# A change to a kernel

A Trainium2 kernel in raw Bass. Each change is traced through the code before it is run; then its result is given, and at the end why.

## The inputs

From the reference program:

~~~python
D_MODEL = 1024
BATCH = 1
SEQ = 256
DEPTH = 2
GRID_W = 64
CTX_LEN = 256
HEAD_DIM = 64
MIX_WIDTH = D_MODEL
A_HEADS = MIX_WIDTH // (2 * HEAD_DIM)
A_WIDTH = A_HEADS * HEAD_DIM
DECAY_LORA = 64
ICLR_LORA = 64
GATE_LORA = 128
B_HEADS = MIX_WIDTH // (2 * HEAD_DIM)
B_KV_HEADS = 2
WINDOW = 128
BLOCK = 128
C_HEADS = MIX_WIDTH // (2 * HEAD_DIM)
NA_KH = 8
NA_KW = 16
NA_QC = 16
NA_KC = 32
D_HEADS = MIX_WIDTH // (2 * HEAD_DIM)
D_KV_HEADS = 2
D_FF = 4 * D_MODEL
ROPE_BASE = 10000.0
NORM_EPS = 1e-6
GN_EPS = 64e-5
NEG_INF = -1e30
ATTN_SCALE = HEAD_DIM ** -0.5
N_EVEN = (DEPTH + 1) // 2
N_ODD = DEPTH // 2
A_IN = 3 * A_WIDTH + 2 * DECAY_LORA + 2 * ICLR_LORA + GATE_LORA
B_IN = (B_HEADS + 2 * B_KV_HEADS) * HEAD_DIM
C_IN = 3 * C_HEADS * HEAD_DIM
D_IN = (D_HEADS + 2 * D_KV_HEADS) * HEAD_DIM
EVEN_IN = A_IN + B_IN
ODD_IN = C_IN + D_IN
DEPTH_2 = 1
NSA_HEADS = 8
NSA_KV_GROUPS = 2
NSA_GROUP = NSA_HEADS // NSA_KV_GROUPS
NSA_HEAD_DIM = 64
ROPE_THETA = 500000.0
def setup_inputs(seed=0):
    out = dict(first_inputs(seed))
    for name, value in second_inputs(seed + 1).items():
        if name != "x":
            out[name + "_2"] = value
    return out
def setup_inputs(seed=0):
    import zlib
    import numpy as np
    out = dict(_drawn_inputs(seed))
    spreads = {}
    factors = {'a_w2': 8.0,
     'a_a0': 4.377,
     'a_gn_w': 3.195,
     'a_gn_b': 6.48,
     'b_sink': 8.0,
     'd_q_gain': 8.0,
     'd_k_gain': 8.0,
     'norm_mix_w_2': 4.207,
     'cmp_pe_k_2': 64.0,
     'cmp_pe_v_2': 64.0,
     'ret_gn_w_2': 8.0,
     'norm_ffn_w_2': 13.117,
     'ffn_conv_b_2': 26.881,
     'norm_final_w_2': 7.788,
     'c_rpb': 3.006}
    for name, (base, spread) in spreads.items():
        noise = np.random.default_rng([zlib.crc32(name.encode()), seed]).standard_normal(out[name].shape)
        drawn = base * np.exp(spread * noise) if base else spread * noise
        out[name] = jnp.asarray(drawn.astype(out[name].dtype))
    for name, factor in factors.items():
        out[name] = (out[name] * factor).astype(out[name].dtype)
    return out
~~~

## The kernel

This version passes the check below. Parts that the changes do not touch are left out, as marked.

~~~python
def program(nc, I, C, out):
    import math
    import concourse.bass as bass
    from concourse import mybir
    from contextlib import ExitStack
    F32, F32R = mybir.dt.float32, mybir.dt.float32r
    ALU = mybir.AluOpType
    ACT = mybir.ActivationFunctionType
    AX = mybir.AxisListType
    MUL, ADD, SUB, MAX = ALU.mult, ALU.add, ALU.subtract, ALU.max
    ctx = ExitStack()
    AREA = 53200
    WIN = []
    with ExitStack() as under:
        for i in range(AREA // 2048):
            WIN.append(under.enter_context(nc.sbuf_tensor(f"window{i}", [128, 2048], F32R)))
    arena = ctx.enter_context(nc.sbuf_tensor("arena", [128, AREA], F32))
    extra = ctx.enter_context(nc.sbuf_tensor("extra", [128, 3584], F32))
# ... lines 19 to 26 left out
        def add(self, fn, after=(), compute=True, place=None):
# ... lines 28 to 42 left out
        def last(self):
            return None if self.tail is None else (self, self.tail)
    PE, VE, SC, GP, SP = Queue("pe", False), Queue("ve", True), Queue("sc", True), Queue("gp", True), Queue("sp", False)
    ENG = [PE, VE, SC, GP]
    def done():
        return [q.last() for q in ENG if q.last() is not None]
    def barrier():
        t = done()
        for q in ENG:
            q.owed = [x for x in t if x[0] is not q] + q.owed
    n_sem = [0]
    def new_sem():
        n_sem[0] += 1
        return ctx.enter_context(nc.semaphore(f"s_d{n_sem[0]}"))
    def load(q, pairs, after=()):
        s = new_sem()
        for i, (dst, src) in enumerate(pairs):
            q.add(lambda e, dst=dst, src=src: e.dma_start(dst, src).then_inc(s, 16) and None,
                  after if i == 0 else (), compute=False)
        return ("dma", s, 16 * len(pairs))
    top = [0]
    def sb(*shape):
        n = 1
        for x in shape:
            n *= x
        a = arena[:, top[0]:top[0] + n]
        top[0] += n
        assert top[0] <= AREA, top[0]
        if len(shape) == 2:
            a = a.rearrange("p (a b) -> p a b", a=shape[0])
        elif len(shape) == 3:
            a = a.rearrange("p (a b c) -> p a b c", a=shape[0], b=shape[1])
        return a
    def sb_aligned(*shape):
        top[0] = (top[0] + 2047) // 2048 * 2048
        return sb(*shape)
    def rr(a, dt=None):
        c = a.offset % AREA
        span = sum((n - 1) * step for step, n in list(a.ap)[1:])
        assert c // 2048 == (c + span) // 2048 < len(WIN), (c, span)
        w = WIN[c // 2048][:, :]
        if dt is not None:
            w = w.bitcast(dt)
        ap = [list(x) for x in a.ap]
        ap[0][0] = w.ap[0][0]
        return bass.AP(tensor=w.tensor, offset=(a.offset // AREA) * 2048 + c % 2048, ap=ap)
    class Pair:
        def __init__(self, hi, lo):
            self.hi, self.lo = hi, lo
    idle = [(b, ()) for b in banks]
    def take():
        assert idle, "no bank"
        return idle.pop(0)
    def give(b, *t):
        idle.append((b, t))
    def mm(o, l, r, start=True, stop=True, after=(), skip=False):
        return PE.add(lambda e: e.matmul(o, l, r, start=start, stop=stop, skip_group_check=skip), after)
    def tr(o, i, idn, after=()):
        return PE.add(lambda e: e.transpose(o, i, idn), after)
    def act(o, i, f, after=(), **k):
        return SC.add(lambda e: e.activation(o, i, f, **k), after)
    def tt(o, a, b, op, after=(), q=VE):
        return q.add(lambda e: e.tensor_tensor(o, a, b, op), after)
    def ts(o, a, s1, s2, op0, op1=None, after=(), q=VE):
        if op1 is None:
            return q.add(lambda e: e.tensor_scalar(o, a, s1, None, op0), after)
        return q.add(lambda e: e.tensor_scalar(o, a, s1, s2, op0, op1), after)
    def stt(o, a, s, b, op0, op1, after=(), q=VE):
        return q.add(lambda e: e.scalar_tensor_tensor(out=o, in0=a, scalar=s, in1=b, op0=op0, op1=op1), after)
    def cp(o, i, after=(), q=VE):
        if q is SC:
            return act(o, i, ACT.Copy, after)
        return q.add(lambda e: e.tensor_copy(o, i), after)
    def recip(o, i, after=()):
        return VE.add(lambda e: e.reciprocal(o, i), after)
    def rmax(o, i, after=()):
        return VE.add(lambda e: e.tensor_reduce(o, i, AX.X, MAX), after)
    def zero(o, after=(), q=GP, v=0.0):
        return q.add(lambda e: e.memset(o, v), after)
    flip = [0]
    def ev(o, i, after=()):
        flip[0] ^= 1
        return cp(o, i, after, SC if flip[0] else VE)
    def split(raw, hi, lo, after, q=None):
        t = act(rr(hi), raw, ACT.Copy, after)
        return tt(rr(lo), raw, rr(hi, F32), SUB, [t], q=q or VE)
    xt_at = top[0]
    XT, XH = sb(8, 512), sb(8, 512)
    X = Pair(XH, XT)
# ... lines 132 to 134 left out
    HIGH = [sb(2048) for _ in range(3)]
# ... lines 136 to 139 left out
    GB = sb(2, 1024)
    VC = sb(512)
    MOD = [sb(48, 2), sb(48, 2)]
    DER = sb(8, 8, 2)
# ... lines 144 to 146 left out
    SV = sb(8, 32)
    arow, arow_free = [sb(256), sb(256)], [None, None]
    sel = sb(2)
    tiny = sb(64)
    ident = sb(128)
    bones = sb(128)
    JUNK = extra[:, 2560:3584]
    ring_sem = [new_sem() for _ in range(NSLOT)]
# ... lines 155 to 160 left out
    def wload(parts):
        s = live[ring_at[0] % len(live)]
        ring_at[0] += 1
        for i, (dst, src) in enumerate(parts(RING[s])):
            SP.add(lambda e, dst=dst, src=src, s=s: e.dma_start(dst, src).then_inc(ring_sem[s], 16) and None,
# ... lines 166 to 168 left out
        w.i, w.ap, w.tok, w.high = s, RING[s], ("dma", ring_sem[s], ring_n[s]), None
        return w
    def wfree(w, t):
        ring_free[w.i] = (t,)
        if w.high is not None:
            high_free[w.high] = (t,)
# ... lines 175 to 179 left out
        raw, hi = w.ap[:, 0:n], HIGH[i][:, 0:n]
        sc, ve = early[0] or (None, None)
# ... lines 182 to 184 left out
        w.high, w.tok = i, t
        return hi
    def cols(W, c0, n, k0=0, nk=8, whole=False):
        src = W[k0 * 128:(k0 + nk) * 128, c0:c0 + n].rearrange("(k p) f -> p k f", p=128)
        w = wload(lambda r: [(r[:, 0:nk * n].rearrange("p (k f) -> p k f", k=nk), src)])
        w.v = w.ap[:, 0:nk * n].rearrange("p (k f) -> p k f", k=nk)
        if whole:
            early[0] = (SC.ops[-1], VE.ops[-1]) if VE.ops else None
        else:
            w.v = Pair(part_ways(w, nk * n).rearrange("p (k f) -> p k f", k=nk), w.v)
        w.nk = nk
        return w
    def cols_of(W, pieces, nk=8):
        tot = sum(n for _, n in pieces)
        def parts(r):
# ... lines 200 to 210 left out
    def mm3(o, l, r, start, stop, after=()):
# ... lines 212 to 214 left out
    def fm(w, f0, x, n, after=()):
        b, free = take()
        for k in range(w.nk):
            t = mm3(b[:, 0:n], [a[:, k, f0:f0 + 128] for a in (w.v.hi, w.v.lo)], [a[:, k, 0:n] for a in (x.hi, x.lo)],
                    k == 0, k == w.nk - 1, [w.tok, *free, *after] if k == 0 else ())
        return b, t
    def tm(w, f0, nf, x, tok, after=()):
        b, free = take()
        s = slice(tok * 128, tok * 128 + 128)
        for k in range(w.nk):
            t = mm3(b[:, 0:nf], [a[:, k, s] for a in (x.hi, x.lo)], [a[:, k, f0:f0 + nf] for a in (w.v.hi, w.v.lo)],
                    k == 0, k == w.nk - 1, [w.tok, *free, *after] if k == 0 else ())
        return b, t
    def by_tokens(w, f0, x, ntok, tmp):
        b, t = fm(w, f0, x, ntok * 128)
        t = cp(tmp[:, 0:ntok * 128], b[:, 0:ntok * 128], [t], SC)
        give(b, t)
        b, free = take()
# ... lines 233 to 243 stand in the diff
    def vec(name, ap):
        nonlocal row
        n = ap.shape[0]
        place[name] = (row, n)
        done_ = 0
        while done_ < n:
            m = min(n - done_, 128 - row % 128)
            pairs.append((VR[row // 128][row % 128:row % 128 + m, :], ap[done_:done_ + m, :]))
            row += m
            done_ += m
    def rows(ap):
# ... lines 255 to 263 stand in the diff
        vec(g, I[g][0].rearrange("d (n q) -> (d n) q", q=128))
    vec("a_r_k", I["a_r_k"][0].rearrange("(n a) q -> n (a q)", a=2))
    for g in ("norm_mix_w_2", "norm_ffn_w_2", "ffn_conv_b_2"):
        vec(g, rows(I[g][0]))
    vec("norm_final_w_2", rows(I["norm_final_w_2"]))
# ... lines 269 to 272 left out
    for g in ("d_q_gain", "d_k_gain"):
        place[g] = (row, 1)
        for a in range(2):
            pairs.append((VR[row // 128][row % 128:row % 128 + 1, a * 64:a * 64 + 64], I[g]))
# ... lines 277 to 295 stand in the diff
            b, free = take()
            for k in range(8):
                q = 32 * (k % 4)
                t = mm(b[q:q + 32, 0:256], SV[:, k, :], w.v[:, k, :], k < 4, k >= 4, [w.tok, t_sv, *free] if k == 0 else ())
# ... lines 300 to 307 left out
            bias = col("b_ada" + str(i), 2 * s, 2).unsqueeze(2).to_broadcast([128, 2, 2])
            t = tt(MOD[i][:, 2 * s:2 * s + 2, :], b[:, 0:4].rearrange("p (a s) -> p a s", s=2), bias, ADD, [t])
            give(b, t)
            yield t
    def run(*gens):
        gens = list(gens)
        while gens:
# ... lines 315 to 321 stand in the diff
                going.append(gens.pop(0))
# ... lines 323 to 328 stand in the diff
                yield x
    def gains(i, g, part, d):
        return stt(DER[:, d, :, :], MOD[i][:, part * 8:part * 8 + 8, :], 1.0,
                   col(g + str(i), 0, 8).unsqueeze(2).to_broadcast([128, 8, 2]), ADD, MUL)
    def spread(vecs, dst, after=()):
        for half in range(2):
            b, free = take()
            for j in range(4):
                t = mm(b[:, j * 128:j * 128 + 128], vecs(half * 4 + j).to_broadcast([128, 128]), ident,
                       after=[*after, *free] if j == 0 else ())
            t = ev(dst[:, half * 512:half * 512 + 512], b[:, :], [t])
            give(b, t)
        return t
# ... lines 342 to 349 left out
    def rstd_of(x, n, eps, k, junk, after=()):
# ... lines 351 to 355 left out
    def turn(src, ntok, dst, gain=None, shift=None, after=(), nf=8):
        for k in range(ntok):
            for q in range(0, nf, 4):
# ... lines 359 to 362 left out
                hi, lo = [a[:, q:q + 4, k * 128:k * 128 + 128] for a in (dst.hi, dst.lo)]
# ... lines 364 to 380 left out
    def normed(k, gain, shift, before=None, after=()):
        t = before(k) if before else None
        yield
        t = act(JUNK, H[:, k, :], ACT.Square, [t, *after], accum_out=RS[:, k, 0:1])
        yield
        t = ts(RS[:, k, 1:2], RS[:, k, 0:1], 1.0 / 1024, 1e-6, MUL, ADD, [t])
        t = act(RS[:, k, 1:2], RS[:, k, 1:2], ACT.Sqrt, [t])
# ... lines 388 to 400 stand in the diff
                    t1 = act(o, i, ACT.Identity, [tp, *after], scale=g, bias=shift(q + j, s) if shift else 0.0)
                elif shift:
                    t1 = ts(o, i, g, shift(q + j, s), MUL, ADD, [tp, *after])
# ... lines 404 to 412 stand in the diff
        return [VE.last()]
    def residual(O, after=()):
        def add(k):
            t = VE.add(lambda e: e.tensor_reduce(RS[:, k, 0:1], SSQ[:, k, :], AX.X, ADD), [SC.last()])
# ... lines 417 to 421 left out
    def out_proj(parts, x, ntok, O, after, ready=None, add=False, gate=False):
        for c in range(4):
            bs = [take() for _ in range(ntok)]
            at, tot = 0, sum(p[2] for p in parts)
            for W, k0, nk in parts:
                w = cols(W, c * 256, 256, k0, nk)
                for k in range(nk):
                    for m_ in range(ntok):
                        b, free = bs[m_]
                        s = slice(m_ * 128, m_ * 128 + 128)
                        dep = [w.tok, *free, *after] if k == 0 else []
# ... lines 433 to 453 left out
    def ffn(i, ntok, xr):
# ... lines 455 to 457 left out
        O = sb(ntok, 1024)
        W = I["w_ff2"][i]
        gate = gate_cols(i, "g_post_ff", 5)
        for part in range(32 // nt):
            ready, later = [], []
# ... lines 463 to 487 left out
    def attend(items, after):
        NP, NT = 4, 3
        P = [GB.rearrange("p a b -> p (a b)")[:, i * 512:i * 512 + 512] for i in range(NP)]
# ... lines 491 to 493 left out
        ready, obank = {}, [None]
# ... lines 495 to 521 left out
        def second(i):
            it = items[i]
            b, free = take()
            for x, (c0, kw, _) in enumerate(it["kts"]):
                t = tr(b[0:kw, x * 128:x * 128 + 128], P[i % NP][:, c0:c0 + kw], ident,
                       [ready[i], *free] if x == 0 else ())
            p_free[i % NP] = (t,)
            nk = len(it["kts"])
            kw = max(k for _, k, _ in it["kts"])
            t = act(PT[i % NT][0:kw, 0:nk * 128], b[0:kw, 0:nk * 128], ACT.Copy, [t, *pt_free[i % NT], *(after if i < NT else ())])
            give(b, t)
            ready[i] = t
        def third(i):
# ... lines 535 to 539 left out
            for x, (c0, kw, v) in enumerate(it["kts"]):
                t = mm(b[po:po + 64, oc:oc + 128], v, PT[i % NT][0:kw, x * 128:x * 128 + 128],
                       it["begin"] and x == 0, it["end"] and x == len(it["kts"]) - 1,
                       [ready[i], *free] if x == 0 else ())
            pt_free[i % NT] = (t,)
# ... lines 545 to 557 stand in the diff
        t = mm(b[:, 0:n], R, x, after=[*after, *free])
        t1 = tt(tmp, b[:, 0:n], sin, MUL, [t])
        give(b, t1)
        tt(x, x, cos, MUL)
        for i, o in enumerate(outs or ()):
            s = slice(64 * i, 64 * i + 64)
            t = tt(o[s], x[s], tmp[s], ADD)
        return t if outs else tt(x, x, tmp, ADD)
    def head_sums(x, sq, n, after, scale=None):
        k = {} if scale is None else {"scale": scale}
        t = act(sq, x, ACT.Square, after, **k)
        b, free = take()
        t = mm(b[:, 0:n], bones, sq, after=[t, *free])
        return b, t
    stores = []
    at_x = lambda i: (lambda f, s: DER[:, i, f, s:s + 1], lambda f, s: MOD[i][:, f, s:s + 1])
    tiles = [normed(k, *at_x(0), after=[t_h]) for k in range(4)]
    for n in range(3):
# ... lines 576 to 581 stand in the diff
    m_layer = top[0]
    OT = sb_aligned(8, 512)
    m_out = top[0]
    pA = sb(15, 512)
    m_b = top[0]
    qB, qZ = sb(4, 256), sb(8, 512)
# ... lines 588 to 593 left out
    t_z = zero(qZ, done())
    t_c = load(SC, [(Rx, C["Rax"]), (cosx, C["cosax"]), (sinx, C["sinax"]), (wmask, C["wmask"]),
# ... lines 596 to 598 left out
    W = I["w_in_even"][0]
    xb = xr
    def a_proj():
        for j in range(15):
            if j % 2 == 0:
                w = cols(W, j * 128, min(256, 1920 - j * 128))
            b, t = fm(w, (j % 2) * 128, X, 512)
            if j % 2 or j == 14:
                wfree(w, t)
            o = pA[:, j, :].rearrange("p (s t) -> p s t", s=2)
            i = b[:, :].rearrange("p (s t) -> p s t", s=2)
            t = act(pA[:, j, :], b[:, :], ACT.Identity, [t], scale=mu0[:, j:j + 1])
            stt(o[:, :, 1:256], i[:, :, 0:255], col("a_mu_prev", j), o[:, :, 1:256], MUL, ADD, [t])
            t = stt(o[:, :, 0:255], i[:, :, 1:256], col("a_mu_next", j), o[:, :, 0:255], MUL, ADD)
            give(b, t)
            yield
# ... lines 615 to 628 left out
        t1 = ev(kB[:, g, :], b[:, :], [t])
# ... lines 630 to 634 left out
    t1 = ev(vB, b[:, :].rearrange("p (k f) -> p k f", k=4), [t])
    give(b, t1)
    b, free = take()
# ... lines 638 to 642 left out
    t = cp(snkb, b[:, 0:8], [t])
    give(b, t)
    tmp = sb(256)
    def b_rotate():
# ... lines 647 to 659 stand in the diff
            po, g = 64 * (h % 2), h // 4
            for qt in range(2):
                q = qZ[:, h, qt * 128:qt * 128 + 128]
                items.append(dict(
# ... lines 664 to 667 left out
        for h in (2 * pair, 2 * pair + 1):
            po, g = 64 * (h % 2), h // 4
            for qt in range(2):
                q = qZ[:, h, 256 + qt * 128:256 + qt * 128 + 128]
                items.append(dict(
                    n=256, mms=[(q, kB[:, g, 256:512], 0, 256)],
# ... lines 674 to 680 stand in the diff
    NCH = 4
    del live[1:]
    spare = [(xt_at, xt_at + 8192), (ring_top - 6144, high_top), (h_at, h_at + 4096), (gb_at, gb_at + 2048)]
    def sp(*shape):
# ... lines 685 to 687 left out
        for i, (a0, a1) in enumerate(spare):
# ... lines 689 to 696 left out
    for _ in range(4):
        z = Slot()
        z.P, z.Q, z.T, z.TT, z.LT, z.LK, z.MB, z.MK = [sp(NCH, 128) for _ in range(8)]
        zero(z.P, done())
        z.free = [zero(z.Q)]
# ... lines 702 to 712 left out
    tri, lvl = sp(2, 2, 128), sp(2, 6, 64)
# ... lines 714 to 716 left out
    t_c = load(SC, [(w2s, I["a_w2"][0].rearrange("d l c -> (d l) c")), (a2s, I["a_a2"][0].rearrange("d l c -> (d l) c")),
# ... lines 718 to 722 left out
    v4 = lambda b: b[:, :].rearrange("p (c t) -> p c t", t=128)
    twice = lambda a: a.unsqueeze(2).to_broadcast([128, NCH, 2, 64])
    two = lambda a: a.rearrange("p c (h t) -> p c h t", h=2)
    HV = [(0, 64), (64, 128)]
    def product(l, r, after):
        b, free = take()
        l, r = (x if isinstance(x, list) else [x] for x in (l, r))
        for c in range(NCH):
            for i in range(len(l)):
                t = mm(b[:, c * 128:c * 128 + 128], l[i](c), r[i](c), i == 0, i == len(l) - 1,
                       [*after, *free] if c == 0 and i == 0 else ())
        return b, t
    def turned(src, dst, after):
        b, free = take()
# ... lines 737 to 745 left out
    at_ = lambda m: (lambda c: m[:, c, :])
    def unit(z, p, d, half, prepared):
        ar, be, ka, Vbd, PN = AR[p % 2], BE[p % 2], KA[p % 2], VB[p % 2], PNs[p]
        c0 = half * NCH
        w0, w1 = c0 * 64, c0 * 64 + 256
        arv = ar[d].rearrange("p a (c t) -> p c a t", t=64)[:, c0:c0 + NCH]
        bev, kav, vv = (a[:, c0:c0 + NCH, :] for a in (c8(be[d]), c8(ka[d]), Vbd))
        for h0, h1 in HV:
            cp(z.P[h0:h1, :, h0:h1], bev[h0:h1], [*z.free, *prepared], SC)
# ... lines 755 to 771 stand in the diff
        tt(two(z.TT), two(z.LT), lm(1 - d, 0), MUL)
        t = tt(z.TT, idc, z.TT, SUB)
        yield
        for l in range(1, 6):
# ... lines 776 to 781 left out
            b2, t2 = product(at_(z.P), at_(z.TT), [t])
            if l < 5:
                t1 = tt(z.T, z.T, v4(b), SUB, [t1])
                give(b, t1)
# ... lines 786 to 792 stand in the diff
        yield
        b, t3 = product(at_(z.TT), at_(z.LT), [t2])
        t3 = act(z.P, v4(b), ACT.Copy, [t3], scale=-1.0)
        give(b, t3)
# ... lines 797 to 820 left out
        z.free = [t]
# ... lines 822 to 878 left out
        b, free = take()
# ... lines 880 to 887 left out
        dep = finished
        yacc, tmp = OT[:, p, :], pA[:, p, :]
# ... lines 890 to 912 left out
        b, free = take()
# ... lines 914 to 926 left out
        b, free = take()
# ... lines 928 to 950 left out
    barrier()
# ... lines 952 to 954 left out
    was = done()
    t_h = load_h(was)
    top[0] = m_out
    OP = Pair(sb_aligned(8, 512), OT)
    early[0] = (SC.ops[-1], VE.ops[-1])
    gate_rows(gate, 2, was)
    ready = [[split(OT[:, k, :], OP.hi[:, k, :], OT[:, k, :], was)] for k in range(8)]
    O = sb(4, 1024)
    out_proj([(I["w_out"][0], 0, 8)], OP, 4, O, (), ready, gate=True)
    add = residual(O, [t_h])
    gains(0, "g_pre_ff", 4, 1)
    ff_x = lambda i, d: (lambda f, s: DER[:, d, f, s:s + 1], lambda f, s: MOD[i][:, 24 + f, s:s + 1])
    xr = norm_turn(4, *ff_x(0, 1), add, [t_h, *was])
    barrier()
    top[0] = m_layer
    O = ffn(0, 4, xr)
    gains(1, "g_pre_mix", 1, 2)
    xr = norm_turn(4, lambda f, s: DER[:, 2, f, s:s + 1], lambda f, s: MOD[1][:, f, s:s + 1], residual(O), [PE.last()])
    barrier()
    top[0] = m_layer
    OT = sb_aligned(8, 256)
    m_c = top[0]
    Rx, cosx, sinx, cmask, flipm = sb(128), sb(256), sb(256), sb(256), sb(128)
    t_c = load(SC, [(Rx, C["Rax"]), (cosx, C["cosax"]), (sinx, C["sinax"]), (cmask, C["cmask"]), (flipm, C["flip"])], done())
    bias = sb(2, 8, 256)
    rp = I["c_rpb"]
    pairs = []
# ... lines 982 to 990 left out
    qD, qZ, kD, vD = sb(4, 256), sb(8, 256), sb(2, 512), sb(4, 128)
    zero(qC, done())
    t_z = zero(qZ)
    W = I["w_in_odd"][0]
# ... lines 995 to 1005 left out
        t1 = ev(kD[:, g, :], b[:, :], [t])
# ... lines 1007 to 1011 left out
    t1 = ev(vD, b[:, :].rearrange("p (k f) -> p k f", k=4), [t])
# ... lines 1013 to 1044 left out
    TMP, SQ = [sb(512) for _ in range(2)], [sb(512) for _ in range(2)]
    qg = sb(1)
    ts(qg, col("d_q_gain"), 0.125, None, MUL)
    def d_rotate(n_):
        tmp, sq = TMP[n_], SQ[n_]
        start, was = done(), ()
        for x, n, g, o in ([(qD[:, j, :], 256, qg, [qZ[:, 2 * j, :], qZ[:, 2 * j + 1, :]]) for j in range(4)] +
                           [(kD[:, j, :], 512, col("d_k_gain"), None) for j in range(2)])[n_::2]:
            b, t = head_sums(x, sq[:, 0:n], n, start)
            yield
            t = ts(tmp[:, 0:n], b[:, 0:n], 1.0 / 64, 1e-6, MUL, ADD, [t, *was])
            give(b, t)
            t = act(tmp[:, 0:n], tmp[:, 0:n], ACT.Sqrt, [t])
# ... lines 1058 to 1063 stand in the diff
    items = []
    for kind in "CD":
        for pair in range(4):
            for h in (2 * pair, 2 * pair + 1):
                po, g = 64 * (h % 2), h // 4
                for qt in range(2):
# ... lines 1070 to 1076 left out
                    dst = OT[:, (0 if kind == "C" else 4) + pair, :]
# ... lines 1078 to 1080 left out
    barrier()
    top[0] = m_c
    OP = Pair(sb_aligned(8, 256), OT)
    gate_rows(gate_cols(1, "g_post_mix", 2), 1, done())
    ready = []
    for k in range(0, 8, 2):
        ready += [[split(OT[:, k:k + 2, :], OP.hi[:, k:k + 2, :], OT[:, k:k + 2, :], ())]] * 2
    O = sb(2, 1024)
    out_proj([(I["w_out"][1], 0, 8)], OP, 2, O, (), ready, gate=True)
    gains(1, "g_pre_ff", 4, 3)
    xr = norm_turn(2, *ff_x(1, 3), residual(O), [PE.last()])
    barrier()
    top[0] = m_layer
    O = ffn(1, 2, xr)
    xr = norm_turn(2, lambda f, s: col("norm_mix_w_2", f), None, residual(O), [PE.last()])
# ... lines 1096 to 1115 stand in the diff
                    (w2v, I["cmp_w2_v_2"][0].rearrange("(t p) d -> p t d", p=128))], done())
    q, qZ = sb(4, 256), sb(8, 256)
    t_z = zero(qZ, done())
# ... lines 1119 to 1125 stand in the diff
        give(b, t)
    kv = {}
    for nm, c0 in (("kc", 512), ("vc", 640), ("ks", 768), ("kw", 1024)):
        kv[nm] = sb(2, 256)
# ... lines 1130 to 1139 left out
        t1 = ev(vsw[:, k, :], b[:, 0:256], [t])
        give(b, t1)
    wfree(w, t)
    gt = sb(2, 24)
    w = cols(W, 1280, 128)
    b, t = by_tokens(w, 0, X, 2, GB[:, 0, :])
    wfree(w, t)
# ... lines 1147 to 1194 stand in the diff
            po, g = 64 * (h % 2), h // 4
            for qt in range(2):
                s = slice(qt * 128, qt * 128 + 128)
                ql = qZ[:, h, s]
                n = 128 * (qt + 1)
                base = dict(po=po, oc=qt * 128, open=False, close=None, begin=False, end=False)
                items.append({**base, "n": 15, "mms": [(ql, kcT[:, g * 15:g * 15 + 15], 0, 15), (ident, cm[:, qt, 0:15], 0, 15)],
                              "m01": c01[:, qt, 0:15], "gate": gt[:, qt, 3 * h:3 * h + 1], "kts": [(0, 15, vcm[0:15, g, :])],
                              "begin": True, "open": h % 2 == 0 and qt == 0})
                for bi, (kn, vo) in enumerate((("ks", 0), ("kw", 128))):
                    items.append({**base, "n": n, "mms": [(ql, kv[kn][:, g, 0:n], 0, n), (ident, caus, n - 128, n)],
# ... lines 1206 to 1212 stand in the diff
            w = cols(Wb, c * 256, 256, 0, nk)
            for k in range(nk):
                for m_ in range(2):
                    b, free = bs[m_]
# ... lines 1217 to 1219 left out
            for m_ in range(2):
                g = ga[:, m_, g0 + c * 256:g0 + c * 256 + 256]
                z = Z[:, m_, c * 256:c * 256 + 256]
                if add:
                    t1 = tt(g, bs[m_][0][:, 0:256], g, MUL, [t])
                    tt(z, z, g, ADD)
# ... lines 1226 to 1273 stand in the diff
            if i == 0:
                t1 = mm(b[:, 0:256], s[:, 0:128], v(0), after=[t, *free])
# ... lines 1276 to 1300 stand in the diff
            b, t = tm(w, 0, 256, zT, m_, r)
            t1 = tt(H[:, m_, c * 256:c * 256 + 256], H[:, m_, c * 256:c * 256 + 256], b[:, 0:256], ADD, [t])
            give(b, t1)
        wfree(w, t)
    barrier()
    top[0] = m_layer
    xr = norm_turn(2, lambda f, s: col("norm_ffn_w_2", f), None, None, done())
    aT = Pair(sb_aligned(24, 256), sb(24, 256))
    U = [sb(256) for _ in range(4)]
    u_free, ready, later = [()] * 4, [], []
# ... lines 1311 to 1317 left out
    W = I["w_ffn_up_2"][0]
    first_w = done()
# ... lines 1320 to 1339 left out
    W = I["w_ffn_down_2"][0]
    O = sb(2, 1024)
    out_proj([(W, 0, 8), (W, 8, 8), (W, 16, 6)], aT, 2, O, (), ready)
    gw, junk, fin = sb(1024), sb(1024), sb(2, 1024)
# ... lines 1344 to 1350 left out
    for q_ in ENG + [SP]:
        if q_.chain:
            prev = None
            for op in q_.ops:
                if op.compute:
                    if prev is not None:
                        op.waits.append((q_, prev))
# ... lines 1358 to 1434 left out
    L = np.zeros((128, 2, 6, 64))
# ... lines 1436 to 1445 left out
    dec = np.zeros((128, 4, 384))
# ... lines 1447 to 1464 left out
    arrays, I, C = {}, {}, {}
# ... lines 1466 to 1468 left out
        I[name] = nc.dram_tensor("in_" + name, a.shape, mybir.dt.float32, kind="ExternalInput").ap()
    for name, a in tables().items():
        arrays["t_" + name] = a
        C[name] = nc.dram_tensor("t_" + name, a.shape, mybir.dt.float32, kind="ExternalInput").ap()
# ... lines 1473 to 1476 left out
~~~

## The check

Each version is built for the chip and then run in the instruction-level simulator with its race detector on. The run must end, and the outputs must be finite and agree with the reference within bounds. A version can fail by a data race, a semaphore race, a deadlock, NaN or inf, wrong values, a read of memory that it has not written, or a refusal by the build. The simulator fills memory that was never written with NaN and refuses most reads of bytes that still belong to an earlier tile.

## Change 1, to the kernel above

~~~diff
--- before.py
+++ after.py
@@ -233,11 +233,10 @@
         for k in range(ntok):
             t = tr(b[:, k * 128:k * 128 + 128], tmp[:, k * 128:k * 128 + 128], ident, [t, *free] if k == 0 else ())
         return b, t
-    t_id = load(SC, [(ident, C["ident"]), (bones, C["bones"]), (sel, C["sel"])])
+    t_id = load(SC, [(ident, C["ident"])])
     def load_h(after=()):
         return load(SC, [(H[:, 0:2, :], I["x"][0].rearrange("(t p) d -> p t d", p=128)),
                          (H[:, 2:4, :], I["ctx"][0].rearrange("(t p) d -> p t d", p=128))], after)
-    t_h = load_h()
     mark = top[0]
     VR = [sb(128) for _ in range(4)]
     place, row, pairs = {}, 0, []
@@ -255,9 +254,13 @@
         return ap.rearrange("(n q) -> n q", q=128)
     vec("c", rows(I["c"][0]))
     vec("c_ctx", rows(I["c_ctx"]))
-    for i in range(2):
-        for g in ("g_pre_mix", "g_post_mix", "g_pre_ff", "g_post_ff", "b_ada"):
-            vec(g + str(i), rows(I[g][i]))
+    t_v0 = load(SC, pairs + [(sel, C["sel"])])
+    pairs = []
+    for g in ("b_ada", "g_pre_mix", "g_post_mix", "g_pre_ff", "g_post_ff"):
+        r, n = row, I[g].shape[1] // 128
+        vec(g, I[g].rearrange("i (n q) -> (i n) q", q=128))
+        for i in range(2):
+            place[g + str(i)] = (r + i * n, n)
     for g in ("a_mu_prev", "a_mu_next", "a_k_k", "a_k_a", "a_gn_w", "a_gn_b"):
         vec(g, rows(I[g][0]))
     for g in ("a_w0", "a_a0"):
@@ -277,19 +280,24 @@
         row += 1
     assert row <= 512
     t_v = load(SC, pairs)
+    t_h = load_h()
+    t_bones = load(SC, [(bones, C["bones"])])
+    b, free = take()
+    t = tr(b[:, 0:16], VR[0][0:16, :], ident[0:16, 0:16], [t_v0, t_id, *free])
+    t0 = cp(VC[:, 0:16], b[:, 0:16], [t])
+    give(b, t0)
+    def col(name, j=0, n=1):
+        r = place[name][0]
+        return VC[:, r + j:r + j + n]
+    act(SV[:, :, 0], col("c", 0, 8), ACT.Silu, [t0, zero(SV, q=VE)])
+    t_sv = act(SV[:, :, 1], col("c_ctx", 0, 8), ACT.Silu)
     b, free = take()
     for i in range(4):
         n = min(128, row - i * 128)
-        t = tr(b[:, i * 128:i * 128 + n], VR[i][0:n, :], ident[0:n, 0:n], [t_v, t_id, *free] if i == 0 else ())
-    t = cp(VC[:, 0:row], b[:, 0:row], [t])
+        t = tr(b[:, i * 128:i * 128 + n], VR[i][0:n, :], ident[0:n, 0:n], [t_v, *free] if i == 0 else ())
+    t = cp(VC[:, 16:row], b[:, 16:row], [t])
     give(b, t)
-    def col(name, j=0, n=1):
-        r = place[name][0]
-        return VC[:, r + j:r + j + n]
-    t = act(SV[:, :, 0], col("c", 0, 8), ACT.Silu, [t, zero(SV)])
-    t_sv = act(SV[:, :, 1], col("c_ctx", 0, 8), ACT.Silu)
-    barrier()
-    top[0] = mark
+    t_vc = t
     def modulation(i, f0=0, f1=24):
         for s in range(f0, f1):
             w = cols(I["w_ada"][i], s * 256, 256, whole=True)
@@ -315,7 +323,7 @@
             for g in list(gens):
                 if next(g, done) is done:
                     gens.remove(g)
-    def staggered(gens):
+    def staggered_(gens):
         going, gens = [], list(gens)
         while gens or going:
             if gens:
@@ -323,6 +331,9 @@
             for g in list(going):
                 if next(g, done) is done:
                     going.remove(g)
+            yield
+    def staggered(gens):
+        run(staggered_(gens))
     def by(n, g):
         for i, x in enumerate(g):
             if i % n == n - 1:
@@ -388,13 +399,12 @@
         t = recip(RS[:, k, 2:3], RS[:, k, 1:2], [t])
         t = ts(DIAG[:, k, :], ident, RS[:, k, 2:3], None, MUL, None, after)
         yield
-        s = 0 if k < 2 else 1
+        s, made = 0 if k < 2 else 1, []
         for q in (0, 4):
             b, free = take()
             for j in range(4):
                 tp = mm(b[:, j * 128:j * 128 + 128], H[:, k, (q + j) * 128:(q + j) * 128 + 128], DIAG[:, k, :],
                         after=[t, *free] if j == 0 else ())
-            hi, lo = [a[:, q:q + 4, k * 128:k * 128 + 128] for a in (X.hi, X.lo)]
             for j in range(4):
                 o, i, g = X.lo[:, q + j, k * 128:k * 128 + 128], b[:, j * 128:j * 128 + 128], gain(q + j, s)
                 if q:
@@ -404,9 +414,13 @@
                 else:
                     t1 = ts(o, i, g, None, MUL, None, [tp, *after])
             give(b, t1)
-            if q == 0:
-                yield
-            split(lo, hi, lo, [t1])
+            made.append(t1)
+        yield
+        parts = [[a[:, q:q + 4, k * 128:k * 128 + 128] for a in (X.lo, X.hi)] for q in (0, 4)]
+        th = [act(rr(hi), lo, ACT.Copy, [t]) for (lo, hi), t in zip(parts, made)]
+        yield
+        for (lo, hi), t in zip(parts, th):
+            tt(rr(lo), lo, rr(hi, F32), SUB, [t])
         yield
     def norm_turn(ntok, gain, shift, before=None, after=()):
         staggered(normed(k, gain, shift, before, after) for k in range(ntok))
@@ -545,13 +559,13 @@
             if it["close"] is not None:
                 tv = cp(it["close"], b[:, 0:256], [t])
                 give(b, tv)
-        for i in range(len(items) + 3):
+        for i in range(len(items) + 4):
             if i < len(items):
                 first(i)
-            if 0 <= i - 2 < len(items):
-                second(i - 2)
             if 0 <= i - 3 < len(items):
-                third(i - 3)
+                second(i - 3)
+            if 0 <= i - 4 < len(items):
+                third(i - 4)
             yield
     def rotate(x, n, R, cos, sin, tmp, after, outs=None):
         b, free = take()
@@ -576,6 +590,7 @@
         for g in tiles:
             next(g)
     run(modulation(0, 0, 8))
+    top[0] = mark
     gains(0, "g_pre_mix", 1, 0)
     staggered(tiles)
     xr = [VE.last()]
@@ -647,13 +662,11 @@
         t = [t_c, *done()]
         for j in range(4):
             rotate(qB[:, j, :], 256, Rx, cosx, sinx, tmp, t, [qZ[:, 2 * j + i, 0:256] for i in range(2)])
-            t = [VE.last()]
             yield
         for g in range(2):
             rotate(kB[:, g, 0:256], 256, Rx, cosx, sinx, tmp, t)
-            t = [VE.last()]
-            yield
-        yield from attend(items, [VE.last()])
+            yield
+        yield from by(3, attend(items, [VE.last()]))
     items = []
     for pair in range(4):
         for h in (2 * pair, 2 * pair + 1):
@@ -674,7 +687,7 @@
                     sink=snkb[:, h:h + 1], po=po, oc=qt * 128, begin=True, end=True,
                     kts=[(k * 128, 128, vB[:, 2 + k, g * 64:g * 64 + 64]) for k in range(2)],
                     open=h % 2 == 0 and qt == 0, close=OT[:, 4 + pair, 256:512] if h % 2 and qt else None))
-    run(a_proj(), by(3, b_rotate()))
+    run(a_proj(), b_rotate())
     barrier()
     top[0] = m_b
     CH0 = math.exp(-0.5)
@@ -755,17 +768,22 @@
             cp(z.Q[h0:h1, :, h0:h1], kav[h0:h1], [*z.free, *prepared], GP)
         dep = [SC.last(), GP.last(), *prepared, *z.free]
         yield
-        for src, L, M in ((z.P, z.LT, z.MB), (z.Q, z.LK, z.MK)):
-            b, t = product(at_(src), at_(arv), dep)
-            tt(two(L), twice(v4(b)[:, :, 0:64]), two(tri[:, d, 0:1, :].to_broadcast([128, NCH, 128])), MUL, [t, t_c])
-            t1 = tt(two(M), twice(v4(b)[:, :, 64:128]), two(tri[:, d, 1:2, :].to_broadcast([128, NCH, 128])), MUL)
-            give(b, t1)
+        b, t = product(at_(z.P), at_(arv), dep)
+        tl = tt(two(z.LT), twice(v4(b)[:, :, 0:64]), two(tri[:, d, 0:1, :].to_broadcast([128, NCH, 128])), MUL, [t, t_c])
+        b2, t2 = product(at_(z.Q), at_(arv), dep)
+        t = cp(two(z.MB), twice(v4(b)[:, :, 64:128]), [tl], SC)
+        give(b, t)
+        cp(two(z.LK), twice(v4(b2)[:, :, 0:64]), [t2], SC)
+        t2 = cp(two(z.MK), twice(v4(b2)[:, :, 64:128]), (), SC)
+        give(b2, t2)
+        for m, i in ((z.LK, 0), (z.MB, 1), (z.MK, 1)):
+            tm_ = tt(two(m), two(m), two(tri[:, d, i:i + 1, :].to_broadcast([128, NCH, 128])), MUL, [t2, t_c], q=GP)
         yield
         lm = lambda d_, l: lvl[:, d_, l, :].unsqueeze(1).unsqueeze(1).to_broadcast([128, NCH, 2, 64])
         idc = ident.unsqueeze(1).to_broadcast([128, NCH, 128])
         b, free = take()
         for c in range(NCH):
-            t = tr(b[:, c * 128:c * 128 + 128], z.LT[:, c, :], ident, [VE.last(), *free] if c == 0 else ())
+            t = tr(b[:, c * 128:c * 128 + 128], z.LT[:, c, :], ident, [tl, *free] if c == 0 else ())
         tt(two(z.T), two(v4(b)), lm(d, 0), MUL, [t])
         give(b, VE.last())
         tt(z.T, idc, z.T, SUB)
@@ -786,7 +804,7 @@
             t = tt(z.TT, z.TT, v4(b2), SUB, [t2])
             give(b2, t)
             yield
-        b, t1 = product(at_(z.LK), at_(vv), [t])
+        b, t1 = product(at_(z.LK), at_(vv), [t, tm_])
         t1 = cp(z.Q, v4(b), [t1], SC)
         give(b, t1)
         t2 = turned(ar[d][:, 0, w0:w1], z.LT, [t])
@@ -1058,6 +1076,7 @@
             yield
             recip(tmp[:, 0:n], tmp[:, 0:n], [t])
             t = stt(x, x, g, tmp[:, 0:n], MUL, MUL)
+            yield
             rotate(x[:, 0:256], 256, Rx, cosx, sinx, tmp[:, 0:256], [t_c, t], o)
             yield
     run(c_proj(), d_rotate(0), d_rotate(1))
@@ -1096,20 +1115,14 @@
     barrier()
     top[0] = m_layer
     W = I["w_in_2"][0]
-    Z = sb(2, 1024)
+    oN, oNh = sb_aligned(4, 256), sb(4, 256)
     ga = sb(2, 2048)
+    qr, kr, vr, gr = sb(4, 256), sb(4, 256), sb(2, 1024), sb(2, 1024)
+    Rr, cosr, sinr, tmpr = sb(128), sb(256), sb(256), sb(256)
     m_n = top[0]
-    first_w = done()
-    for j in range(8):
-        w = cols(W, 4376 + j * 256, 256)
-        for k in range(2):
-            b, t = tm(w, 0, 256, X, k, first_w if j == 0 else ())
-            t1 = act(ga[:, k, j * 256:j * 256 + 256], b[:, 0:256], ACT.Sigmoid, [t])
-            give(b, t1)
-        wfree(w, t)
-    oN, oNh = sb_aligned(4, 256), sb(4, 256)
     Rn, cosn, sinn, caus, cm, c01 = sb(128), sb(256), sb(256), sb(128), sb(2, 16), sb(2, 16)
     w2k, w2v = sb(2, 128), sb(2, 64)
+    t_r = load(SC, [(Rr, C["Rret"]), (cosr, C["cosret"]), (sinr, C["sinret"])], done())
     t_c = load(SC, [(Rn, C["Rnsa"]), (cosn, C["cosnsa"]), (sinn, C["sinnsa"]), (caus, C["caus"]), (cm, C["cmpm"]), (c01, C["cmp01"]),
                     (w2k[:, :, 0:64], I["cmp_w2_k_2"][0].rearrange("(t p) d -> p t d", p=128)),
                     (w2k[:, :, 64:128], I["cmp_w2_k_2"][0].rearrange("(t p) d -> p t d", p=128)),
@@ -1119,7 +1132,7 @@
     for j in range(4):
         if j % 2 == 0:
             w = cols(W, j * 128, 256)
-        b, t = fm(w, (j % 2) * 128, X, 256)
+        b, t = fm(w, (j % 2) * 128, X, 256, xr)
         if j % 2:
             wfree(w, t)
         t = ts(q[:, j, :], b[:, 0:256], 0.125, None, MUL, None, [t])
@@ -1147,48 +1160,53 @@
     t1 = act(gt, b[:, 0:256].rearrange("p (k f) -> p k f", k=2)[:, :, 0:24], ACT.Sigmoid, [t])
     give(b, t1)
     tmp = sb(256)
-    t = [t_c, *done()]
-    for x, o in [(q[:, j, :], [qZ[:, 2 * j, :], qZ[:, 2 * j + 1, :]]) for j in range(4)] + \
-            [(kv[n_][:, g, :], None) for n_ in ("ks", "kw") for g in range(2)]:
-        rotate(x, 256, Rn, cosn, sinn, tmp, t, o)
-        t = [VE.last()]
     blk = sb(16, 2, 15)
     hid, hidT = sb(256), sb(2, 30)
     kcT, vcm = sb(30), sb(2, 64)
-    for nm, pe, w1 in (("kc", "cmp_pe_k_2", "cmp_w1_k_2"), ("vc", "cmp_pe_v_2", "cmp_w1_v_2")):
-        dep = done()
-        for h in range(2):
-            v = kv[nm][:, h, :].rearrange("p (c s) -> p s c", s=16)
-            for par in range(2):
-                s = slice(par * 64, par * 64 + 64)
-                for e_ in range(2):
-                    tt(blk[s, e_ * 8:e_ * 8 + 8, h, :], v[s, par::2, e_:e_ + 15],
-                       col(pe, e_ * 8, 8)[s].unsqueeze(2).to_broadcast([64, 8, 15]), ADD, dep)
-        b, free = take()
-        for half in range(2):
-            w = cols(I[w1][0], 0, 256, half * 8, 8, whole=True)
-            for k in range(8):
-                t = mm(b[0:30, 0:256], blk[:, half * 8 + k, :, :], w.v[:, k, :], half == 0 and k == 0, half == 1 and k == 7,
-                       [w.tok, VE.last(), *free] if k == 0 else ())
-            wfree(w, t)
-        t = act(hid[0:30, :], b[0:30, 0:256], ACT.Gelu_apprx_tanh, [t])
-        give(b, t)
-        b, free = take()
-        for k in range(2):
-            t = tr(b[:, k * 32:k * 32 + 30], hid[0:30, k * 128:k * 128 + 128], ident[0:30, 0:30], [t, *free])
-        t = cp(hidT, b[:, 0:64].rearrange("p (k c) -> p k c", k=2)[:, :, 0:30], [t])
-        give(b, t)
-        b, free = take()
-        if nm == "kc":
+    def n_prepare():
+        t = [t_c, t_z, *done()]
+        for x, o in [(q[:, j, :], [qZ[:, 2 * j, :], qZ[:, 2 * j + 1, :]]) for j in range(4)] + \
+                [(kv[n_][:, g, :], None) for n_ in ("ks", "kw") for g in range(2)]:
+            rotate(x, 256, Rn, cosn, sinn, tmp, t, o)
+            yield
+        for nm, pe, w1 in (("kc", "cmp_pe_k_2", "cmp_w1_k_2"), ("vc", "cmp_pe_v_2", "cmp_w1_v_2")):
+            dep = [SC.last(), VE.last()]
+            for h in range(2):
+                v = kv[nm][:, h, :].rearrange("p (c s) -> p s c", s=16)
+                for par in range(2):
+                    s = slice(par * 64, par * 64 + 64)
+                    for e_ in range(2):
+                        tt(blk[s, e_ * 8:e_ * 8 + 8, h, :], v[s, par::2, e_:e_ + 15],
+                           col(pe, e_ * 8, 8)[s].unsqueeze(2).to_broadcast([64, 8, 15]), ADD, dep)
+            b, free = take()
+            for half in range(2):
+                w = cols(I[w1][0], 0, 256, half * 8, 8, whole=True)
+                for k in range(8):
+                    t = mm(b[0:30, 0:256], blk[:, half * 8 + k, :, :], w.v[:, k, :], half == 0 and k == 0, half == 1 and k == 7,
+                           [w.tok, VE.last(), *free] if k == 0 else ())
+                wfree(w, t)
+                yield
+            t = act(hid[0:30, :], b[0:30, 0:256], ACT.Gelu_apprx_tanh, [t])
+            give(b, t)
+            yield
+            b, free = take()
             for k in range(2):
-                t = mm(b[:, 0:30], w2k[:, k, :], hidT[:, k, :], k == 0, k == 1, [t, t_c, *free])
-            t = cp(kcT, b[:, 0:30], [t])
-        else:
-            for h in range(2):
+                t = tr(b[:, k * 32:k * 32 + 30], hid[0:30, k * 128:k * 128 + 128], ident[0:30, 0:30], [t, *free])
+            t = cp(hidT, b[:, 0:64].rearrange("p (k c) -> p k c", k=2)[:, :, 0:30], [t])
+            give(b, t)
+            yield
+            b, free = take()
+            if nm == "kc":
                 for k in range(2):
-                    t = mm(b[0:15, h * 64:h * 64 + 64], hidT[:, k, h * 15:h * 15 + 15], w2v[:, k, :], k == 0, k == 1, [t, t_c, *free])
-            t = cp(vcm[0:15], b[0:15, 0:128].rearrange("p (h d) -> p h d", h=2), [t])
-        give(b, t)
+                    t = mm(b[:, 0:30], w2k[:, k, :], hidT[:, k, :], k == 0, k == 1, [t, t_c, *free])
+                t = cp(kcT, b[:, 0:30], [t])
+            else:
+                for h in range(2):
+                    for k in range(2):
+                        t = mm(b[0:15, h * 64:h * 64 + 64], hidT[:, k, h * 15:h * 15 + 15], w2v[:, k, :], k == 0, k == 1, [t, t_c, *free])
+                t = cp(vcm[0:15], b[0:15, 0:128].rearrange("p (h d) -> p h d", h=2), [t])
+            give(b, t)
+        yield from attend(items, [VE.last(), GP.last()])
     items = []
     for pair in range(4):
         for h in (2 * pair, 2 * pair + 1):
@@ -1206,7 +1224,32 @@
                                   "gate": gt[:, qt, 3 * h + 1 + bi:3 * h + 2 + bi],
                                   "kts": [(k * 128, 128, vsw[:, k, vo + g * 64:vo + g * 64 + 64]) for k in range(qt + 1)],
                                   "end": bi == 1, "close": oN[:, pair, :] if bi == 1 and h % 2 and qt else None})
-    run(attend(items, done()))
+    def r_proj():
+        for dst, c0, sc in ((qr, 1304, 1.0), (kr, 1816, 128 ** -0.5)):
+            for j in range(4):
+                if j % 2 == 0:
+                    w = cols(W, c0 + j * 128, 256)
+                b, t = fm(w, (j % 2) * 128, X, 256)
+                if j % 2:
+                    wfree(w, t)
+                t = ts(dst[:, j, :], b[:, 0:256], sc, None, MUL, None, [t])
+                give(b, t)
+                yield
+        turns = iter([qr[:, j, :] for j in range(4)] + [kr[:, j, :] for j in range(4)])
+        ready = [t_r, t]
+        for dst, c0, n in ((vr, 2328, 4), (gr, 3352, 4), (ga, 4376, 8)):
+            for j in range(n):
+                w = cols(W, c0 + j * 256, 256)
+                for k in range(2):
+                    b, t = tm(w, 0, 256, X, k)
+                    t1 = ev(dst[:, k, j * 256:j * 256 + 256], b[:, 0:256], [t])
+                    give(b, t1)
+                    if k:
+                        wfree(w, t)
+                        for x in [x for _, x in zip(range(1), turns)]:
+                            rotate(x, 256, Rr, cosr, sinr, tmpr, ready)
+                    yield
+    run(n_prepare(), r_proj())
     def branch(Wb, x, nk, g0, add, after):
         for c in range(4):
             bs = [take() for _ in range(2)]
@@ -1226,48 +1269,27 @@
                 else:
                     t1 = tt(z, bs[m_][0][:, 0:256], g, MUL, [t])
                 give(bs[m_][0], t1)
-    t = split(oN, oNh, oN, done())
-    branch(I["w_nsa_branch_2"][0], Pair(oNh, oN), 4, 0, False, [t])
+            yield
     barrier()
     top[0] = m_n
-    Rr, cosr, sinr = sb(128), sb(256), sb(256)
-    dec = sb(4, 384)
-    gw = sb(1024)
-    t_c = load(SC, [(Rr, C["Rret"]), (cosr, C["cosret"]), (sinr, C["sinret"]), (dec, C["dec"])], done())
-    spread(lambda k: col("ret_gn_w_2", k), gw, done())
-    qr, kr, vr, gr = sb(4, 256), sb(4, 256), sb(2, 1024), sb(2, 1024)
-    for dst, c0, sc in ((qr, 1304, 1.0), (kr, 1816, 128 ** -0.5)):
-        for j in range(4):
-            if j % 2 == 0:
-                w = cols(W, c0 + j * 128, 256)
-            b, t = fm(w, (j % 2) * 128, X, 256)
-            if j % 2:
-                wfree(w, t)
-            t = ts(dst[:, j, :], b[:, 0:256], sc, None, MUL, None, [t, *done()])
-            give(b, t)
-    for dst, c0, f in ((vr, 2328, ACT.Copy), (gr, 3352, ACT.Silu)):
-        for j in range(4):
-            w = cols(W, c0 + j * 256, 256)
-            for k in range(2):
-                b, t = tm(w, 0, 256, X, k)
-                t1 = act(dst[:, k, j * 256:j * 256 + 256], b[:, 0:256], f, [t])
-                give(b, t1)
-            wfree(w, t)
-    tmp = sb(256)
-    t = [t_c, *done()]
-    for x in [qr[:, j, :] for j in range(4)] + [kr[:, j, :] for j in range(4)]:
-        rotate(x, 256, Rr, cosr, sinr, tmp, t)
-        t = [VE.last()]
-    ST = [sb(384) for _ in range(2)]
-    oR, junk = sb(2, 1024), sb(256)
-    st_free = [(), ()]
-    for h in range(4):
-        s = ST[h % 2]
+    Z = sb(2, 1024)
+    dec, gw = sb(4, 384), sb(1024)
+    t_c = load(SC, [(dec, C["dec"])], done())
+    was = done()
+    t_n = split(oN, oNh, oN, ())
+    act(ga, ga, ACT.Sigmoid)
+    t_g = act(gr, gr, ACT.Silu)
+    ST = [sb(384) for _ in range(4)]
+    oR = sb(2, 1024)
+    a0, a1, a2 = tiny[:, 0:8], tiny[:, 8:16], tiny[:, 16:24]
+    def retention(h):
+        s = ST[h]
         b, free = take()
-        mm(b[:, 0:256], kr[:, h, 0:128], qr[:, h, :], after=[*done(), *free])
+        mm(b[:, 0:256], kr[:, h, 0:128], qr[:, h, :], after=[*was, *free])
         t = mm(b[:, 256:384], kr[:, h, 128:256], qr[:, h, 128:256])
-        t = tt(s, b[:, 0:384], dec[:, h, :], MUL, [t, t_c, *st_free[h % 2]])
-        give(b, t)
+        t = tt(s, b[:, 0:384], dec[:, h, :], MUL, [t, t_c])
+        give(b, t)
+        yield
         for i in range(2):
             b, free = take()
             v = lambda k: vr[:, k, h * 256:h * 256 + 256]
@@ -1276,25 +1298,46 @@
             else:
                 mm(b[:, 0:256], s[:, 128:256], v(0), True, False, [t, *free])
                 t1 = mm(b[:, 0:256], s[:, 256:384], v(1), False, True)
-                st_free[h % 2] = (t1,)
-            o = oR[:, i, h * 256:h * 256 + 256]
-            k0 = 4 * (2 * h + i)
-            a0, a1, a2 = [tiny[:, k0 + x:k0 + x + 1] for x in range(3)]
-            t1 = act(o, b[:, 0:256], ACT.Copy, [t1], accum_out=a0)
+            o, c = oR[:, i, h * 256:h * 256 + 256], 4 * i + h
+            t1 = act(o, b[:, 0:256], ACT.Copy, [t1], accum_out=a0[:, c:c + 1])
             give(b, t1)
-            ts(a0, a0, -1.0 / 256, None, MUL, None, [t1])
-            t1 = ts(o, o, a0, None, ADD)
-            t1 = act(junk, o, ACT.Square, [t1], accum_out=a1)
-            t1 = ts(a1, a1, 1.0 / 256, 1e-6, MUL, ADD, [t1])
-            t1 = act(a1, a1, ACT.Sqrt, [t1])
-            recip(a2, a1, [t1])
-            stt(o, o, a2, gw[:, h * 256:h * 256 + 256], MUL, MUL)
-            tt(o, o, gr[:, i, h * 256:h * 256 + 256], MUL)
+            ts(a0[:, c:c + 1], a0[:, c:c + 1], -1.0 / 256, None, MUL, None, [t1])
+            t1 = ts(o, o, a0[:, c:c + 1], None, ADD)
+            yield
+            act(JUNK[:, 0:256], o, ACT.Square, [t1], accum_out=a1[:, c:c + 1])
+        yield
+    run(branch(I["w_nsa_branch_2"][0], Pair(oNh, oN), 4, 0, False, [t_n, t_g]), staggered_(retention(h) for h in range(4)))
+    spread(lambda k: col("ret_gn_w_2", k), gw, was)
+    t = ts(a1, a1, 1.0 / 256, 1e-6, MUL, ADD, [SC.last()])
+    t = act(a1, a1, ACT.Sqrt, [t])
+    recip(a2, a1, [t])
     oT = Pair(*[XH[:, i:i + 4, :].rearrange("p a (b c) -> p (a b) c", b=2) for i in (0, 4)])
-    r = turn(oR, 2, oT, after=done())
-    branch(I["w_ret_branch_2"][0], oT, 8, 1024, True, r)
+    for i in range(2):
+        for h in range(4):
+            o, c = oR[:, i, h * 256:h * 256 + 256], 4 * i + h
+            t = stt(o, o, a2[:, c:c + 1], gw[:, h * 256:h * 256 + 256], MUL, MUL, [SC.last()] if c == 0 else ())
+            t = tt(o, o, gr[:, i, h * 256:h * 256 + 256], MUL, [t], q=GP)
+        for q in (0, 4):
+            b, free = take()
+            for j in range(4):
+                t1 = tr(b[:, j * 128:j * 128 + 128], oR[:, i, (q + j) * 128:(q + j) * 128 + 128], ident, [t, *free] if j == 0 else ())
+            hi, lo = [a[:, q:q + 4, i * 128:i * 128 + 128] for a in (oT.hi, oT.lo)]
+            give(b, split(b[:, :].rearrange("p (a c) -> p a c", a=4), hi, lo, [t1]))
+    r = [VE.last()]
     zT = Pair(*[XT[:, i:i + 4, :].rearrange("p a (b c) -> p (a b) c", b=2) for i in (0, 4)])
-    r = turn(Z, 2, zT, after=done())
+    def z_turn(c):
+        b, free = take()
+        for j in range(2):
+            for k in range(2):
+                t = tr(b[:, (2 * j + k) * 128:(2 * j + k) * 128 + 128], Z[:, k, c * 256 + j * 128:c * 256 + j * 128 + 128],
+                       ident, [VE.last(), *free] if j + k == 0 else ())
+        hi, lo = [a[:, 2 * c:2 * c + 2, :].rearrange("p a b -> p (a b)") for a in (zT.hi, zT.lo)]
+        give(b, split(b[:, :], hi, lo, [t]))
+        return [VE.last()]
+    for c, _ in enumerate(branch(I["w_ret_branch_2"][0], oT, 8, 1024, True, r)):
+        if c:
+            z_turn(c - 1)
+    r = z_turn(3)
     for c in range(4):
         w = cols(I["w_mix_out_2"][0], c * 256, 256)
         for m_ in range(2):
~~~

### Trace

1. Hunks in order.
 - The `ident`/`bones`/`sel` load is split. `sel` joins `t_v0`, `bones` gets its own token `t_bones`, and `t_h` is issued later.
 - `vec` order changes. `VC[:, 0:16]` is made first, `SV` is zeroed on VE, and a barrier goes.
 - `staggered_` is added. `normed` defers the hi/lo split. `attend` shifts `second` and `third` by one trip.
 - `top[0] = mark` moves behind `modulation(0, 0, 8)`.
 - `b_rotate` loses its `t = [VE.last()]` links.
 - `unit` moves mask work to SC and GP.
 - `d_rotate` gains a yield.
 - The last layer gets a new layout, `n_prepare` beside `r_proj`, `retention` beside `branch`, and `z_turn`.

2. Early vectors. `c` and `c_ctx` give 8 rows each, so rows 0 to 15 of `VR[0]`. The first transpose waits `[t_v0, t_id, *free]` and the copy fills `VC[:, 0:16]`. `act(SV[:, :, 0], ...)` waits `t0` and the VE zero, and the second Silu follows on the SC chain. The later transposes wait `t_v`, and the second copy writes only `VC[:, 16:row]`, disjoint from what SC reads. `b_ada` has n = 48, so its places are 16 and 64; the four gains follow from 112 with n = 8. `vec` cuts at row 128 and `VC` is indexed by global row, so the crossing is harmless.

3. Does VE read `ident` for `DIAG` before it lands? PE waited `t_id`, and the VE copy `t0` waited PE. The VE chain carries that order. `sel` is counted in `t_v0`, which PE also waits.

4. Who waits for `bones`? Before, `t_id` covered three DMAs with a count of 48, and the transpose waited it. Now `t_id` counts 16 for `ident` alone. The new line is `t_bones = load(SC, [(bones, C["bones"])])`. `load` makes a fresh semaphore with `new_sem()` and issues `dma_start(...).then_inc(s, 16)`. The only carrier of that semaphore is the returned token. No added line uses `t_bones`, and an unchanged line could not use a name created by this diff. The printed reader is `mm(b[:, 0:n], bones, sq, after=[t, *free])`, where `t` is the SC Square and `free` the bank tokens. In `d_rotate`, `start` is `done()`, built from `q.last()` of PE, VE, SC and GP.

5. Could another order cover it? `barrier()` and `done()` collect queue tokens, not the semaphore of a load. The constructor of `Queue` is left out, but every other load in view has its token passed explicitly. A later SC load such as `t_c` is waited by PE. The Trainium skill's DMA page says completion is not FIFO per issuing engine and that a later k = 1 DMA's semaphore says nothing about an earlier k = 16 DMA's other 15 engines. The SC chain also leaves issue order only, since the DMA is `compute=False`. On the printed lines the PE read of `bones` therefore has no wait on its DMA write's own token, however far apart in time.

6. `t_vc` is also unused. Its producer is a VE copy, and `gains` and the modulation bias are on the same VE chain. PE and SC readers of `VC` come after VE results they wait on, so this is not the same fault.

7. VR reuse. `top[0] = mark` now follows modulation. The PE transposes of `VR` precede later PE products, and `OT` evacuations wait those products. Allocations in left-out lines cannot be judged.

8. `normed`: `made` holds one token per q. Each hi copy waits its token, and each VE subtraction waits the hi copy. The bank is given with the evacuation token.

9. `attend`: at trip 4, `first(4)` writes `P[0]`; `second(0)` ran at trip 3 and set `p_free[0]`. At trip 6, `second(3)` takes `PT[0]`, freed by `third(0)` at trip 4. The last trip, len+3, runs the last `third`.

10. `b_rotate`: `tmp` is written and read by VE only, in its chain. Each `mm` of `x` precedes the in-place VE write through `t`. Dropping the links opens nothing.

11. `unit`: `tl` reads bank b on VE, then SC reads it after `[tl]`, so the two engines do not meet there. b2 is read by SC only. GP masks `LK`, `MB`, `MK` in SBUF after `t2`, the last SC copy. The `LK` product waits `tm_`, the last GP operation, before PE goes on. GP touches no PSUM, and its operands are legal.

12. `n_prepare` and `r_proj`: blk rewrites on the second name follow VE's `hidT` copy, which waited PE after the first products. `r_proj` holds one weight across a yield, while `n_prepare` takes at most one more in that step. The slot count is left out.

13. `retention`: four `ST` tiles, one per h. Column c = 4i + h runs 0 to 7 in `a0`, `a1`. The final statistics wait `SC.last()`, which follows every Square. GP multiplies by `gr` after VE, which waited SC past its Silu. In `z_turn`, c = 3 writes feature tiles 6 and 7, columns matching `(2 * j + k) * 128`; `XT` was last read before the barrier.

14. Weighing. Step 4 stands on every schedule: the first `head_sums` reads `bones` with no wait on `t_bones`. The values would probably have landed, so wrong numbers are less likely than a report of unordered accesses. The risk to this forecast is a left-out line or a detector that orders DMAs of one queue. Forecast: a data race on `bones`.

Verdict before the run: it fails with a data race (chance of passing: 25 in 100).

### Result

The version failed with a data race.

~~~text
RaceCondition: Single-core race (core 0)
READ(arena) without proper synchronization with prior op WRITE(arena) which is DVE instruction #25, but this READ is only synchronized with DVE instructions through #20.
Prior Instruction I-4968 : DVE TensorScalarPtr wait:S[s_ve]>=24 out=[dt.float32@arena_set+29376:[[53200, 128], [1, 16]]] in=[dt.float32@arena_set+29200:[[53200, 128], [1, 16]], 1, dt.float32@arena_set+28784:[[53200, 128], [1, 8], [0, 2]]] op0=AluOpType.add reverse0=False op1=AluOpType.mult reverse1=False apply_transpose=False is_tensor_scalar_addr=False is_scalar_tensor_tensor=True is_tensor_tensor_scan=False negate_second_output=False  update:S[s_ve]++1
Current Instruction I-603 : ACT Activation wait:S[s_sc]>=19 out=[dt.float32@arena_set+2048:[[53200, 128], [1, 128]]] in=[dt.float32@bank3_set:[[512, 128], [1, 128]], dt.float32@arena_set+29192:[[53200, 128], [1, 1]], dt.float32@arena_set+29384:[[53200, 128], [1, 1]], 0] func=ActivationFunctionType.Identity  update:S[s_sc]++1
~~~

## Trying a fix

The read is the second input of `ACT Activation` I-603: `gain(4, 0)` at 29384, inside the 16 values of `DER` from 29376 that DVE #25, the `stt` in `gains`, writes. Output 2048 is 4 * 512, so this is the `q == 4` branch of `normed`, k = 0. Three `next(g)` passes create `DIAG` before `gains` is called, so `tp` need not wait for #25; the message says it reaches only #20. Before, the `q == 0` split put an SC copy behind the VE `ts` that follows `gains`, and the SC chain carried that order. The change moved both splits behind both halves. The repair must supply that VE token: `made[0]` is exactly it and keeps the deferred splits. Step 4's `bones` load also has a reader with no wait on its token. `b_rotate` can give PE `t_bones` before the printed `head_sums` calls.

~~~diff
--- before.py
+++ after.py
@@ -409,5 +409,5 @@
                 o, i, g = X.lo[:, q + j, k * 128:k * 128 + 128], b[:, j * 128:j * 128 + 128], gain(q + j, s)
                 if q:
-                    t1 = act(o, i, ACT.Identity, [tp, *after], scale=g, bias=shift(q + j, s) if shift else 0.0)
+                    t1 = act(o, i, ACT.Identity, [tp, made[0], *after], scale=g, bias=shift(q + j, s) if shift else 0.0)
                 elif shift:
                     t1 = ts(o, i, g, shift(q + j, s), MUL, ADD, [tp, *after])
@@ -660,5 +660,5 @@
     tmp = sb(256)
     def b_rotate():
-        t = [t_c, *done()]
+        t = [t_c, t_bones, *done()]
         for j in range(4):
             rotate(qB[:, j, :], 256, Rx, cosx, sinx, tmp, t, [qZ[:, 2 * j + i, 0:256] for i in range(2)])
~~~

`made[0]` is a VE operation behind `gains` in the VE chain, so the SC read of `DER` and of `MOD` is covered for every tile. It is already issued, so it cannot form a cycle. `t_bones` counts 16 for one DMA and holds PE before later `bones` reads. No space is added. The remaining risk is a fault in the rewritten last layer, or in left-out lines, that the first report hid; its banks and weight slots cannot be counted fully. Chance of passing: 66 in 100.

The patched version passed the check.

The pass confirms that `made[0]` closes the `DER` read; it was not run on a chip. Correction: "the second input" is 29192, the `MOD` bias; 29384 is third. The patch cures the fault and keeps both deferred splits, but orders more than the read needs: `made[0]` is the token of the last of VE's four `q == 0` operations, so SC's `q == 4` half waits for all four. "The repair must supply that VE token" is therefore too strict: a wait on the token of the `stt` in `gains` would also reach the writer of `DER`. The pass does not show that the `t_bones` hunk was needed.

## Why change 1 failed

The rule is the message's: a read of what another engine wrote needs a wait that reaches its writer, and a per-partition scale is a read. Before the change the SC Copy of the first half's split, queued between the two halves, carried that wait. The Trainium skill's overview says that engines are independent and unsynchronised access to the same memory is a real hazard, so a chip could use stale gains (not run).

The trace in hindsight. The outcome was reached by a different cause. The forecast in step 14 was "a data race on `bones`", resting on steps 4 and 5; the message names `DER`. The patched version adds a wait on `t_bones` together with the `DER` wait, and `Queue` is left out.

Step 8 states true waits ("Each hi copy waits its token") but never asks what orders `scale=g`; the old Copy's second role was missed there. Step 6 looked at `gains` only on VE. Steps 5, 7 and 12 lean on left-out lines. The recounts 48, 16, 64 and 112 hold.

To carry over. When a change moves an instruction that carried a cross-engine wait, list the later instructions on that engine that relied on it, including their per-partition `scale` and `bias` operands, and find for each a remaining wait that reaches the operand's writer.
